# A change to a kernel

A Trainium2 kernel in Tile. Each change is traced through the code before it is run; then its result is given, and at the end why.

## The inputs

From the reference program:

~~~python
D_MODEL = 1024
BATCH = 1
SEQ = 1024
DEPTH = 2
DEC_BATCH = 8
DEC_SEQ = 8
PAST_LEN = 8192
PAGE_SIZE = 128
N_PAIRS = DEPTH // 2
A_WIDTH = D_MODEL // 2
CONV_WIDTH = 3
B_WIDTH = D_MODEL // 2
HEAD_SIZE = 64
B_HEADS = B_WIDTH // HEAD_SIZE
DECAY_LORA = 64
AAA_LORA = 64
C_WIDTH = D_MODEL // 2
POOL_WINDOWS = (2, 4, 8, 16)
POOL_GROUPS = len(POOL_WINDOWS)
POOL_GROUP_DIM = C_WIDTH // POOL_GROUPS
POOL_HIST = max(POOL_WINDOWS) - 1
D_WIDTH = D_MODEL // 2
CHUNK = 128
D_GROUPS = 4
D_GROUP_DIM = D_WIDTH // D_GROUPS
SHIFT_COLS = 3 * B_WIDTH + DECAY_LORA + AAA_LORA
EVEN_COLS = 4 * A_WIDTH + SHIFT_COLS + B_WIDTH
ODD_COLS = 2 * C_WIDTH + 3 * D_WIDTH
RMS_EPS = 1e-6
LN_EPS = 1e-5
GN_EPS = 64e-5
kernel_name = "hybrid_conv_rwkv7_pool_chunkmlp_step"
_drawn_inputs = setup_inputs
def setup_inputs(seed: int = 0) -> dict:
    key = jax.random.key(seed)
    ks = jax.random.split(key, 32)
    nrm = lambda i, shape, s=1.0: s * jax.random.normal(ks[i], shape, jnp.float32)
    return {
        "x_prompt": nrm(0, (BATCH, SEQ, D_MODEL)),
        "x_sample": nrm(1, (DEC_BATCH, DEC_SEQ, D_MODEL)),
        "state_conv": nrm(2, (N_PAIRS, DEC_BATCH, CONV_WIDTH - 1, A_WIDTH)),
        "state_shift": nrm(3, (N_PAIRS, DEC_BATCH, SHIFT_COLS)),
        "state_wkv": nrm(4, (N_PAIRS, DEC_BATCH, B_HEADS, HEAD_SIZE, HEAD_SIZE), 0.3),
        "state_pool": nrm(5, (N_PAIRS, DEC_BATCH, POOL_HIST, C_WIDTH)),
        "norm_w": 1.0 + nrm(6, (DEPTH, D_MODEL), 0.1),
        "final_norm_w": 1.0 + nrm(7, (D_MODEL,), 0.1),
        "w_in_even": nrm(8, (N_PAIRS, D_MODEL, EVEN_COLS), D_MODEL ** -0.5),
        "conv_w": nrm(9, (N_PAIRS, CONV_WIDTH, A_WIDTH), CONV_WIDTH ** -0.5),
        "shift_mu": jax.random.uniform(ks[10], (N_PAIRS, SHIFT_COLS), jnp.float32),
        "w0": 0.5 + nrm(11, (N_PAIRS, B_WIDTH), 0.5),
        "w2": nrm(12, (N_PAIRS, DECAY_LORA, B_WIDTH), 0.5 * DECAY_LORA ** -0.5),
        "a0": nrm(13, (N_PAIRS, B_WIDTH), 0.1),
        "a2": nrm(14, (N_PAIRS, AAA_LORA, B_WIDTH), 0.5 * AAA_LORA ** -0.5),
        "k_k": 0.85 + nrm(15, (N_PAIRS, B_WIDTH), 0.1),
        "k_a": 1.0 + nrm(16, (N_PAIRS, B_WIDTH), 0.1),
        "r_k": nrm(17, (N_PAIRS, B_HEADS, HEAD_SIZE), 0.1),
        "gn_g": 1.0 + nrm(18, (N_PAIRS, B_WIDTH), 0.1),
        "gn_b": nrm(19, (N_PAIRS, B_WIDTH), 0.01),
        "w_out_even": nrm(20, (N_PAIRS, A_WIDTH + B_WIDTH, D_MODEL), (A_WIDTH + B_WIDTH) ** -0.5),
        "w_in_odd": nrm(21, (N_PAIRS, D_MODEL, ODD_COLS), D_MODEL ** -0.5),
        "pool_w": nrm(22, (N_PAIRS, POOL_GROUPS, POOL_GROUP_DIM, POOL_GROUP_DIM), POOL_GROUP_DIM ** -0.5),
        "pool_scale": 1.0 + nrm(23, (N_PAIRS, C_WIDTH), 0.1),
        "v_ln_g": 1.0 + nrm(24, (N_PAIRS, D_WIDTH), 0.1),
        "v_ln_b": nrm(25, (N_PAIRS, D_WIDTH), 0.01),
        "spatial_w": nrm(26, (N_PAIRS, D_GROUPS, CHUNK, CHUNK), CHUNK ** -0.5),
        "spatial_b": 1.0 + nrm(27, (N_PAIRS, D_GROUPS, CHUNK), 0.1),
        "w_out_odd": nrm(28, (N_PAIRS, C_WIDTH + D_WIDTH, D_MODEL), (C_WIDTH + D_WIDTH) ** -0.5),
    }
def setup_inputs(seed=0):
    import zlib
    import numpy as np
    out = dict(_drawn_inputs(seed))
    spreads = {}
    factors = {'gn_b': 8.0, 'v_ln_b': 5.621}
    for name, (base, spread) in spreads.items():
        noise = np.random.default_rng([zlib.crc32(name.encode()), seed]).standard_normal(out[name].shape)
        drawn = base * np.exp(spread * noise) if base else spread * noise
        out[name] = __import__('jax').numpy.asarray(drawn.astype(out[name].dtype))
    for name, factor in factors.items():
        out[name] = (out[name] * factor).astype(out[name].dtype)
    return out
~~~

## The kernel

This version passes the check below. Parts that the changes do not touch are left out, as marked.

~~~python
import numpy as np
import concourse.bass as bass
import concourse.tile as tile
from concourse import mybir
F32 = mybir.dt.float32
F32R = mybir.dt.float32r
AF = mybir.ActivationFunctionType
ALU = mybir.AluOpType
AX = mybir.AxisListType
PSUM = bass.MemoryType.PSUM
DRAM = bass.MemoryType.DRAM
KT = 8
RB = 10
# ... lines 14 to 19 stand in the diff
PV = {}
_o = 0
for _n, _w in (("norm0", 8), ("norm1", 8), ("normf", 8), ("mu", 13), ("k_k", 4), ("k_a", 4), ("r_k", 4),
               ("a0", 4), ("gn_g", 4), ("gn_b", 4), ("cw0", 4), ("cw1", 4), ("cw2", 4),
               ("pscale", 4), ("ln_g", 4), ("ln_b", 4), ("w0", 4)):
# ... lines 25 to 29 left out
for _n, _w in (("ident", 128), ("mG", 128), ("mGm", 128), ("mGs", 128), ("half", 1), ("halfm", 1), ("bd", 2),
# ... lines 31 to 34 left out
def constants():
# ... lines 36 to 40 left out
    put("ident", np.eye(128))
    j = np.arange(64)
    si, ti = (i % 64)[:, None], j[None]
    half = np.where(i < 64, -0.5, 1.0)[:, None]
    g = np.concatenate([half * (si < ti), half * (si <= ti)], 1)
    put("mG", g)
    put("mGm", np.roll(g, 64, 0))
    put("mGs", g * np.tile(si // 8 == ti // 8, (1, 2)))
# ... lines 49 to 60 left out
def build(nc, tc, a):
    from contextlib import ExitStack
    ctx = ExitStack()
    ctx.enter_context(tc.manual_schedule(engines={mybir.EngineType.PE}))
    def pool(name, bufs=1, space=None, es=ctx, **kw):
        if space is not None:
            kw["space"] = space
        return es.enter_context(tc.tile_pool(name=name, bufs=bufs, **kw))
    def mk(p, shape, name, bufs=1, dt=F32):
        return p.tile(list(shape), dt, name=name, tag=name, bufs=bufs)
    V, A, G, PE = nc.vector, nc.scalar, nc.gpsimd, nc.tensor
    mm, tt, stt = PE.matmul, V.tensor_tensor, V.scalar_tensor_tensor
    act = A.activation
    cpool = pool("const")
    wpool = pool("w")
    pd = pool("pd", space=PSUM)
# ... lines 77 to 82 left out
    def P(name, j):
        o, w = PV[name]
        return pv[:, o + j:o + j + 1]
    ident = C("ident")
    nhalf = mk(cpool, [128, 8], "nhalf")
    G.memset(nhalf, 0.5)
    nc.scalar.dma_start(pv, a["pv"])
    A.mul(nhalf, nhalf, -1.0)
    a0h = mk(cpool, [128, 4], "a0h")
    V.tensor_scalar(a0h, pv[:, PV["a0"][0]:PV["a0"][0] + 4], 0.5, None, ALU.mult)
    w0h = mk(cpool, [128, 4], "w0h")
    V.tensor_scalar(w0h, pv[:, PV["w0"][0]:PV["w0"][0] + 4], 0.5, None, ALU.mult)
    kah = mk(cpool, [128, 4], "kah")
    V.tensor_scalar(kah, pv[:, PV["k_a"][0]:PV["k_a"][0] + 4], 0.5, None, ALU.mult)
    kah1 = mk(cpool, [128, 4], "kah1")
    V.tensor_scalar(kah1, pv[:, PV["k_a"][0]:PV["k_a"][0] + 4], -0.5, 1.0, ALU.mult, ALU.add)
    kkbd = mk(cpool, [128, 4, 2], "kkbd")
# ... lines 100 to 103 left out
    G.memset(go_on, 1.0)
    G.memset(go_on[:, ::64], 0.0)
    onesc = mk(cpool, [128, 2], "onesc")
    G.memset(onesc, 1.0)
    urgent = tc.high_priority
# ... lines 109 to 111 left out
    def weight(src):
        out = []
        for q in range(2):
            raw = mk(wpool, [128, 4, 128], "wraw", 4)
            with tc.issue_after(first["x"].pop(0) if len(first["x"]) > 1 else first["x"][0]):
                nc.sync.dma_start(raw, src[:, 4 * q:4 * q + 4, :])
            hi = mk(wpool, [128, 4, 128], "whi", WB, F32R)
            lo = mk(wpool, [128, 4, 128], "wlo", WB, F32R)
            with tc.high_priority():
                A.copy(hi, raw)
                tt(lo, raw, hi.bitcast(F32), ALU.subtract)
# ... lines 123 to 135 stand in the diff
            step(x)
    def finish():
        while streams:
            step(min(streams, key=lambda x: x[0]))
    def product(ps, w, h, c0, n):
        for k in range(KT):
            wh, wl = w[k // 4]
            hh, hl = h[k]
            mm(ps, wh[:, k % 4, :], hh[:, c0:c0 + n], start=k == 0, stop=False)
            mm(ps, wh[:, k % 4, :], hl[:, c0:c0 + n], start=False, stop=False)
            mm(ps, wl[:, k % 4, :], hh[:, c0:c0 + n], start=False, stop=k == KT - 1)
            if k in (3, 7):
                half_done()
    def split_to(hi, lo, x):
        A.copy(hi, x)
        tt(lo, x, hi.bitcast(F32), ALU.subtract)
    def token_rstd(acc, n, ms, psp, pname, pb=2):
        ng = (n + 127) // 128
        ss = mk(psp, [128, 512], pname, pb)
        for g in range(ng):
            t = min(128, n - 128 * g)
            mm(ss[:t, g:g + 1], acc[:, 128 * g:128 * g + t], onesc[:, 0:1], start=True, stop=True)
        for g, k, t in ((0, n // 128, 128), (n // 128, 1, n % 128)):
            if t:
                V.tensor_scalar(ms[:t, g:g + k], ss[:t, g:g + k], 1.0 / 1024, RMS_EPS, ALU.mult, ALU.add)
                G.tensor_tensor(ms[:t, g:g + k], ms[:t, g:g + k], nhalf[:t, 0:k], ALU.pow)
    def spread_rstd(ms, n, sp, psp, pname, dname="d", rstd=None, pb=2):
# ... lines 163 to 165 left out
        for g, k, t in ((0, n // 128, 128), (n // 128, 1, n % 128)):
            if t:
                V.tensor_copy(rx[:t, g:g + k, :], ms[:t, g:g + k].unsqueeze(2).broadcast_to([t, k, 128]))
        for g in range(ng):
            t = min(128, n - 128 * g)
            PE.transpose(rt[:, 128 * g:128 * g + t], rx[:t, g, :], ident[:t, :t])
        if rstd is None:
            rstd = mk(sp, [128, 384], "rms_r", 1)
        A.copy(rstd[:, :n], rt[:, :n])
        return rstd
# ... lines 176 to 179 left out
    rw = pool("rw", es=l0)
    pc = pool("pc", 4, space=PSUM, es=l0)
    spare = [1, 0, 0]
    def psum_d(n):
        t = mk(pc, [128, 512], "pp", 4) if spare and spare.pop() else mk(pd, [128, 512], "dn", 2)
        return t[:, :n]
# ... lines 186 to 189 left out
    V.tensor_scalar(kkn_, pv[:, PV["k_k"][0]:PV["k_k"][0] + 4], -1.0, None, ALU.mult)
# ... lines 191 to 194 left out
    G.memset(pcarry, 0.0)
    def raw_h(B):
        n, c0 = B.n, B.c0
        acc, h, xs = mk(cpool, [128, 384], "acc"), [], []
        for q in range(3):
            t = mk(rw, [128, 8, 128], "GT", 6).rearrange("p a b -> p (a b)")
            for k in range(3 * q, min(3 * q + 3, KT)):
# ... lines 202 to 205 left out
                A.mul(hi[:, :n], x, P("norm0", k))
                stt(lo[:, :n], x, P("norm0", k), hi.bitcast(F32)[:, :n], ALU.mult, ALU.subtract)
                h.append((hi, lo))
                xs.append(x)
                if k == 1:
                    first["x"] = [getattr(ld, "ins", ld)]
        first["x"].append(getattr(ld, "ins", ld))
        with tc.issue_after(getattr(ld, "ins", ld)):
            nc.sync.dma_start(cst, a["cst"])
        for k, x in enumerate(xs):
            if k == 0:
                sqi = act(acc[:, :n], x, AF.Square)
            else:
                sq = tmp()
                sqi = act(sq[:, :n], x, AF.Square)
                tt(acc[:, :n], acc[:, :n], sq[:, :n], ALU.add)
        with tc.issue_after(getattr(sqi, "ins", sqi)):
            nc.scalar.dma_start(wa2, a["wa2"])
            nc.scalar.dma_start(shst, a["shift"])
            nc.scalar.dma_start(cvst, a["conv"])
# ... lines 226 to 237 stand in the diff
        acc = mk(cpool, [128, 384], "acc")
        for k in range(KT):
            x = mk(ev, [128, 384], "x", 6)
            nc.sync.dma_start(x[:, :n], a["xT"][k, :, c0:c0 + n])
            if k == 0:
                act(acc[:, :n], x[:, :n], AF.Square)
            else:
                sq = mk(ev, [128, 384], "d", 1)
                act(sq[:, :n], x[:, :n], AF.Square)
                tt(acc[:, :n], acc[:, :n], sq[:, :n], ALU.add)
        B.acc = acc
    def rms_token(B):
        B.ms0 = mk(ev, [128, 4], "rms_m", 2)
        token_rstd(B.acc, B.n, B.ms0, pd, "dn")
    def rms_spread(B):
        B.rstd = spread_rstd(B.ms0, B.n, ev, pd, "dn")
    def rms_h(B):
        n, c0 = B.n, B.c0
        h = []
        for k in range(KT):
            x = mk(ev, [128, 384], "x", 6)
            nc.sync.dma_start(x[:, :n], a["xT"][k, :, c0:c0 + n])
            with urgent():
                stt(x[:, :n], x[:, :n], P("norm0", k), B.rstd[:, :n], ALU.mult, ALU.mult)
            hi = mk(ring, [128, 384], "hi", RB, F32R)
            lo = mk(ring, [128, 384], "lo", RB, F32R)
            with urgent():
                split_to(hi[:, :n], lo[:, :n], x[:, :n])
            h.append((hi, lo))
# ... lines 267 to 277 stand in the diff
        else:
            A.copy(q[:, 1:1 + n], ps)
        if B.i == 0:
            G.memset(q[:, 0:1], 0.0)
        else:
            G.tensor_copy(q[:, 0:1], carry[:, j:j + 1])
        d = mk(ev, [128, 384], "d", 1)
        tt(d[:, :n], q[:, 0:n], q[:, 1:1 + n], ALU.subtract)
        if B.i == 0:
            tt(d[:, 0:65:8], shst[:, j, :], q[:, 1:66:8], ALU.subtract)
            G.tensor_copy(shout[:, j, 0:8], q[:, 8:65:8])
        if B.i < 2:
            G.tensor_copy(carry[:, j:j + 1], q[:, n:n + 1])
# ... lines 291 to 315 stand in the diff
        for p in range(4):
            w = weight(a["win0"][29 + p])
            ps = psum_d(n)
            product(ps, w, h, 0, n)
            z = mk(ev, [128, 384], "yst", 2)
            if B.i == 0:
                tt(z[:, :n], ps, B.rstd, ALU.mult)
            act(z[:, :n], z[:, :n] if B.i == 0 else ps, AF.Silu)
            nc.sync.dma_start(B.sz[:, p, :n], z[:, :n])
    def mixer_a(B, h, js):
# ... lines 326 to 329 left out
        def part(t):
            w = weight(a["win0"][t])
            ps = psum_d(n)
            product(ps, w, h, 0, n)
            return ps
        for j in js:
            ps = part(8 + j)
            ac = mk(ev, [128, 384], "ma", 3)
            with urgent():
                if smp:
                    tt(ac[:, :n], ps, B.rstd2, ALU.mult)
                else:
                    A.copy(ac[:, :n], ps)
# ... lines 343 to 345 left out
            with urgent():
                G.tensor_copy(up[:, 0:2], pcarry[:, j, :])
                tt(up[:, 2:2 + npr], ps[:, s0:], ac[:, s0:n], ALU.mult)
                if smp:
                    us = mk(ev, [128, 8, 10], "us", 1)
                    G.tensor_copy(us[:, :, 0:2], cvst[:, j])
                    v8 = lambda x: x.rearrange("p (b t) -> p b t", b=8)
                    tt(us[:, :, 2:10], v8(ps[:, 0:64]), v8(ac[:, 0:64]), ALU.mult)
                A.mul(cv[:, s0:n], up[:, 2:2 + npr], P("cw2", j))
                stt(cv[:, s0:n], up[:, 1:1 + npr], P("cw1", j), cv[:, s0:n], ALU.mult, ALU.add)
                stt(cv[:, s0:n], up[:, 0:npr], P("cw0", j), cv[:, s0:n], ALU.mult, ALU.add)
                G.tensor_copy(pcarry[:, j, :], up[:, npr:npr + 2])
                if B.i == 2:
                    G.tensor_copy(cvout[:, j, 8, :], up[:, npr:npr + 2])
                if smp:
                    c8 = v8(cv[:, 0:64])
                    A.mul(c8, us[:, :, 2:10], P("cw2", j))
                    stt(c8, us[:, :, 1:9], P("cw1", j), c8, ALU.mult, ALU.add)
                    stt(c8, us[:, :, 0:8], P("cw0", j), c8, ALU.mult, ALU.add)
                    G.tensor_copy(cvout[:, j, 0:8, :], us[:, :, 8:10])
            ps = part(12 + j)
            sz = mk(ev, [128, 384], "ma", 3)
            with urgent():
                if smp:
                    tt(cv[:, :n], cv[:, :n], B.rstd, ALU.mult)
                    tt(sz[:, :n], ps, B.rstd, ALU.mult)
# ... lines 372 to 380 left out
    XTs = [mk(rw, [128, 8, 64], f"xt{q}") for q in range(3)]
    state = {"SV": None}
    go_on8 = XTs[0].rearrange("p a b -> p (a b)")[:, 0:256]
    G.memset(go_on8, 1.0)
    G.memset(go_on8[:, ::8], 0.0)
    def tmp(name="tm", bufs=3):
        return mk(rw, [128, 512], name, bufs)
    def pp():
        return mk(pc, [128, 512], "pp", 4)
    def big4(name="iv"):
        return mk(rw, [128, 32, 32], name, 2)
    def v3(x, n=4):
        return x.rearrange("p (a b) -> p a b", a=n)
    def of_half(x, e, how="(p e) s t -> e s p t"):
        return x.rearrange(how, e=2)[e]
    def rwkv_begin(B):
# ... lines 397 to 399 left out
        B.ng = (n - s0) // 128
        B.gl = ([(0, 64, None)] if smp else []) + [(s0 + 128 * g, 128, g) for g in range(B.ng)]
        B.i0 = 1 if smp else 0
        B.nch = 2 * B.ng + B.i0
        B.PC = mk(rw, [128, 6, 4], "PC", 2)
        B.GT, B.BK, B.AR, B.XT = {}, {}, {}, {}
        B.bon = mk(dr, [128, 4, 384], f"bn{B.i}")
        B.vd = mk(dr, [384, 512], f"vd{B.i}")
        B.yr = mk(dr, [128, 4, 384], f"yr{B.i}")
        B.dl = mk(dr, [B.nch, 8, 64, 64], f"dl{B.i}")
    def rwkv_prep(B, t0, T, g):
        cols = slice(t0, t0 + T)
        nc_ = 8 if g is None else 2
        ng_ = 1 if g is None else 2
        Lc = T // nc_
        BK = B.BK[g] = mk(units, [128, 4, 2, 2, 64], "BK", 3)
        AR = B.AR[g] = mk(units, [128, 4, 2, 2, 64], "AR", 3)
        sb, sk, sa, sr = (X[:, :, 0:ng_, q, :] for X in (BK, AR) for q in (0, 1))
        def c4(x):
            return x.rearrange("p a (c s) -> p a c s", c=nc_)
        if g is None:
            m4 = lambda x: x[:, :, 0, :].rearrange("p a (c s) -> p a c s", c=8)
# ... lines 422 to 432 stand in the diff
            act(ta[:, s], ap[:, s], AF.Tanh, bias=a0h[:, p:p + 1], scale=0.5)
# ... lines 434 to 454 stand in the diff
        c4p = lt[:, :4 * T].rearrange("p (a c s) -> p a c s", a=4, c=nc_)
# ... lines 456 to 464 stand in the diff
        kkn = tmp("kkn", 1)[:, :4 * T]
# ... lines 466 to 472 stand in the diff
            act(kp[:, s], ta[:, s], AF.Identity, scale=kah[:, p:p + 1], bias=kah1[:, p:p + 1])
        tt(v3(kp), v3(kp), B.KS[:, :, cols], ALU.mult)
        stt(ta, ta, 1.0, kkn, ALU.add, ALU.mult)
        def scaled(x, q):
            x = x.rearrange("p (a c s) -> p a c s", a=4, c=nc_)
            if g is None:
                tt(m4((sb, sk)[q]), x, iP, ALU.mult)
            else:
# ... lines 481 to 495 stand in the diff
            for p in range(4):
                for e in range(2):
                    r = slice(64 * e, 64 * e + 64)
                    mm(gp[e][:, p * 128:(p + 1) * 128], BK[r, p, c, :, :].rearrange("p a s -> p (a s)"),
                       AR[r, p, c, :, :].rearrange("p a s -> p (a s)"), start=True, stop=True)
            for e in range(2):
                tt(GT[:, e::2, :], v3(gp[e]), m[e].unsqueeze(1).broadcast_to([128, 4, 128]), ALU.mult)
            B.GT[ci] = GT
            i = 0 if g is None else B.i0 + ci
            if g is None:
                nc.gpsimd.dma_start(B.dl[i].rearrange("h s t -> s h t"), GT[0:64, :, 0:64])
# ... lines 507 to 533 stand in the diff
        Q = 2 * n8
        Lb = big4()
        for (t0, T, g) in B.gl:
            lo, k = (0, 1) if g is None else (i0 + 2 * g, 2)
# ... lines 538 to 541 left out
        X = big4()
        G.memset(X[:Q], 0.0)
        G.memset(X[:Q].rearrange("p a b -> p (a b)")[:, 0:1024:33], 1.0)
        prod = mk(rw, [128, 256], "prod")
        for q in range(31):
# ... lines 547 to 551 left out
            tt(o, o, pr, ALU.add)
# ... lines 553 to 556 left out
        V.tensor_copy(Xn[:n8], X[:n8].rearrange("p k i -> p i k"))
        B.dn = mk(dr, [nch, 8, 32, 32], f"dn{B.i}")
        nc.gpsimd.dma_start(B.dn.rearrange("i h k t -> (i h) k t"), Xn[:n8])
    def rwkv_merge(B, g):
# ... lines 561 to 567 stand in the diff
        i = 2 * g + B.i0
# ... lines 569 to 575 stand in the diff
                j = 4 * c + p
                for e in range(2):
                    mm(qps[64 * e + 32:64 * e + 64, j * 32:j * 32 + 32],
                       B.GT[2 * g + c][64 * e:64 * e + 32, 2 * p + e, 32:64], X11[64 * e:64 * e + 32, j, :],
                       start=True, stop=True)
        qs = mk(rw, [128, 8, 32], "qs", 1)
# ... lines 582 to 588 stand in the diff
                r = slice(64 * e + 32, 64 * e + 64)
                mm(xps[64 * e:64 * e + 32, j * 32:j * 32 + 32], qs[r, j, :], XT[r, j, 32:64], start=True, stop=True)
        for e in range(2):
            r = slice(64 * e, 64 * e + 32)
            A.copy(XT[r, :, 32:64], v3(xps[r, 0:256], 8))
        for c in range(2):
            for e in range(2):
                r = slice(64 * e, 64 * e + 64)
                A.copy(B.GT[2 * g + c][r, e::2, 0:64], B.AR[g][r, :, c, 0, :])
    def vload(B, dst, l0_, e):
        nc.sync.dma_start(dst, B.vd[l0_:l0_ + 64, 256 * e:256 * e + 256].rearrange("s (p v) -> s p v", p=4))
# ... lines 600 to 602 left out
    def sample_parts(B):
        t = big4("i4").rearrange("p a b -> p (a b)")
        bkT, UV = v3(t[:, 0:512], 8), v3(t[:, 512:1024], 8)
        for e in range(2):
            vload(B, UV[64:128, e::2, :], 0, e)
        bps = pp()
        for p in range(4):
            PE.transpose(bps[:, p * 128:(p + 1) * 128], B.BK[None][:, p, 0, :, :].rearrange("p a s -> p (a s)"), ident)
        A.mul(bkT, v3(bps, 8), C("half"))
        return bkT, UV
    def chunk_parts(B, g, c):
# ... lines 614 to 616 left out
        bps = [pp(), pp()]
        for p in range(4):
            for e in range(2):
                r = slice(64 * e, 64 * e + 64)
                PE.transpose(bps[e][:, p * 64:(p + 1) * 64], B.BK[g][r, p, c, :, :].rearrange("p a s -> p (a s)"),
                             ident[r, r])
        for e in range(2):
            A.mul(bkT[:, :, e, :], v3(bps[e][:, 0:256]), C("halfm" if e else "half"))
        return bkT, UV
    def group_norm(yp, T):
        y3 = v3(yp[:T], 8)
        sm = mk(rw, [128, 8], "gsm", 1)
        V.tensor_reduce(sm[:T], y3, AX.X, ALU.add)
        V.tensor_scalar(sm[:T], sm[:T], 1.0 / 64, None, ALU.mult)
        yc = tmp("yc", 2)
        yc3 = v3(yc[:T], 8)
        tt(yc3, y3, sm[:T].unsqueeze(2).broadcast_to([T, 8, 64]), ALU.subtract)
        sq = tmp("iP", 1)
        act(sq[:T], yc[:T], AF.Square)
        vs = mk(rw, [128, 8], "gvs", 1)
        V.tensor_reduce(vs[:T], v3(sq[:T], 8), AX.X, ALU.add)
        V.tensor_scalar(vs[:T], vs[:T], 1.0 / 64, GN_EPS, ALU.mult, ALU.add)
        G.tensor_tensor(vs[:T], vs[:T], nhalf[:T], ALU.pow)
        tt(yc3, yc3, vs[:T].unsqueeze(2).broadcast_to([T, 8, 64]), ALU.mult)
        return yc
    def group_out(B, yc, t0, T):
        bz = tmp()[:, :4 * T]
        nc.sync.dma_start(v3(bz), B.bon[:, :, t0:t0 + T])
        z = tmp()[:, :4 * T]
        nc.sync.dma_start(v3(z), B.sz[:, :, t0:t0 + T])
        ft = pp()
        if T == 64:
            for p in range(4):
                PE.transpose(ft[:, p * T:(p + 1) * T], yc[:T, p * 128:(p + 1) * 128], ident[:T, :T])
        else:
            for c in range(2):
                for p in range(4):
                    for e in range(2):
                        r, q = slice(64 * e, 64 * e + 64), p * T + 64 * c
                        j = (4 * c + p) * 64
                        mm(ft[r, q:q + 64], yc[r, j:j + 64], ident[r, r], start=True, stop=True)
        y = tmp("iP", 1)[:, :4 * T]
        for p in range(4):
            s = slice(p * T, (p + 1) * T)
            act(y[:, s], ft[:, s], AF.Identity, scale=P("gn_g", p), bias=P("gn_b", p))
        tt(y, y, bz, ALU.add)
        tt(y, y, z, ALU.mult)
        nc.sync.dma_start(B.yr[:, :, t0:t0 + T], v3(y))
    def rwkv_chunk(B, g, c, parts, yps):
        l0_ = B.gl[g + B.i0][0] + 64 * c
        XT, AR, GT = B.XT[g], B.AR[g], B.GT[2 * g + c]
# ... lines 668 to 671 left out
        if SV is None:
            SV = mk(rw, [128, 4, 2, 64], "SV", 2)
            for e in range(2):
                G.memset(SV[half[e], :, e, :], 0.0)
        if (g, c) == (0, 0):
            vload2(B, SV, l0_)
        def cols(p, q=0):
            return slice(q + 64 * p, q + 64 * p + 64)
        rps = mk(pc, [128, 512], "pch", 1)
        for p, e in heads:
            mm(rps[half[e], cols(p)], GT[:, 2 * p + e, 0:64], SV[:, p, e, :], start=True, stop=True)
        RH = mk(rw, [128, 4, 64], "RH", 1)
        A.copy(RH, v3(rps[:, 0:256]))
# ... lines 685 to 704 stand in the diff
            s3 = v3(sps[half[e], 0:256])
            tt(s3, s3, SV[half[e], :, e, :], ALU.add)
            tt(SVn[half[e], :, e, :], s3, B.PC[half[e], 2 * g + c, :].unsqueeze(2).broadcast_to([64, 4, 64]), ALU.mult)
        if not last:
# ... lines 709 to 713 left out
    def rwkv_sample(B):
        GT, AR = B.GT[4], B.AR[None]
        def s0(p):
            t = tmp()
            nc.sync.dma_start(t, a["wkv"][2 * p:2 * p + 2].rearrange("e k b v -> (e k) (b v)"))
            return v3(t, 8)
        ab = mk(rw, [128, 8, 128], "GT", 6).rearrange("k (p e) (q t) -> k p e q t", e=2, q=2)
        G.memset(ab, 0.0)
        for e in range(2):
            A.copy(ab[64 * e:64 * e + 64, :, e], AR[64 * e:64 * e + 64, :, 0])
# ... lines 724 to 735 stand in the diff
            for o in range(2):
                v, t = slice(64 * o, 64 * o + 64), slice(8 * o, 8 * o + 8)
                for e in range(2):
                    x = ra[u][v, :, :, e, :, t]
                    A.copy(r1[0:64, 4 * u + e:4 * u + 4:2].rearrange("v p (b t) -> v p b t", b=4)[:, :, :, t],
# ... lines 741 to 781 stand in the diff
            for e in range(2):
                tt(v3(exs[e], 8), UV[:, 2 * p + e:2 * p + e + 1, :].broadcast_to([128, 8, 64]),
                   C("bmask").unsqueeze(2).broadcast_to([128, 8, 64]), ALU.mult)
            for e in range(2):
                mm(sp[64 * e:64 * e + 64], bkT[:, 2 * p + e, :], exs[e], start=True, stop=True)
            tt(S0, v3(sp, 8), S0, ALU.add)
            tt(S0, S0, B.PCs[:, p, :].unsqueeze(2).broadcast_to([128, 8, 64]), ALU.mult)
            nc.sync.dma_start(a["wkvs"][2 * p:2 * p + 2].rearrange("e k b v -> (e k) b v"), S0)
    def out_proj0(B, norms={}):
# ... lines 791 to 793 left out
        for k in range(KT):
# ... lines 795 to 799 left out
            h.append((hi, lo))
        acc = None
        for t in range(8):
            if t in norms:
                norm1(norms[t])
            w = weight(a["wout0"][t])
            ps = psum_d(n)
            product(ps, w, h, 0, n)
# ... lines 808 to 811 left out
            with urgent():
                tt(x[:, :n], ps, x[:, :n], ALU.add)
                if t == 0:
                    acc = mk(cpool, [128, 384], "acc")
                    act(acc[:, :n], x[:, :n], AF.Square)
                else:
                    sq = mk(ev, [128, 384], "d", 1)
                    act(sq[:, :n], x[:, :n], AF.Square)
                    tt(acc[:, :n], acc[:, :n], sq[:, :n], ALU.add)
# ... lines 821 to 823 left out
        late.append((B, acc))
# ... lines 825 to 832 left out
    for i in range(3):
        B = Blk()
        B.i, (B.c0, B.n) = i, BLK[i]
        Bs.append(B)
# ... lines 837 to 840 left out
    def recur(B):
        merged = [0]
        B.done = 0
        def merge():
            for t0, T, g in B.gl:
# ... lines 846 to 875 stand in the diff
        return merge(), chain()
    def prep(B, before=None):
# ... lines 878 to 904 stand in the diff
    rms_token(b2)
    mixer_a(b1, hs[1], (1, 2))
# ... lines 907 to 919 stand in the diff
    nc.scalar.dma_start(a["shout"], shout)
    nc.scalar.dma_start(a["cvout"], cvout)
    l0.close()
    hp = pool("hp", es=ctx, reuse_waits="tile")
# ... lines 924 to 928 left out
    def norm1(B):
        n, c0 = B.n, B.c0
        r = spread_rstd(B.ms, n, hp, pl, "pl", "rx", pb=PLB)
        for k in range(KT):
            x = mk(hp, [128, 384], "xn", 3)
            nc.sync.dma_start(x[:, :n], x1dr[(B.i, k)][:, :n])
            stt(x[:, :n], x[:, :n], P("norm1", k), r[:, :n], ALU.mult, ALU.mult)
            split_to(*h1[B.i][k], x[:, :n])
    out_proj0(b2, {1: b0, 2: b1})
    l0r.close()
    e1p = pool("e1p", es=l1, side="right", reuse_waits="tile")
    plst = mk(e1p, [128, 4, 8, 15], "plst")
    nc.scalar.dma_start(plst, a["poolst"])
    pw = mk(e1p, [128, 4, 128], "pw")
    nc.scalar.dma_start(pw, a["pool_w"])
    ws = mk(e1p, [128, 4, 128], "ws")
    nc.scalar.dma_start(ws, a["spT"])
    wss = mk(e1p, [64, 4, 64], "wss")
    G.memset(wss, 0.0)
# ... lines 948 to 951 left out
    cb = mk(e1p, [128, 4, 128], "cb")
    nc.scalar.dma_start(cb, a["spb"].partition_broadcast(128))
    cbs = mk(e1p, [128, 4, 64], "cbs")
    for b in range(8):
        G.tensor_copy(cbs[:, :, 8 * b:8 * b + 8], cb[:, :, 0:8])
    ones = mk(e1p, [128, 128], "ones")
    G.memset(ones, 1.0)
    lng = mk(e1p, [64, 512], "lng")
    nc.scalar.dma_start(lng, a["ln_g"].partition_broadcast(64))
    lnb = mk(e1p, [64, 512], "lnb")
    nc.scalar.dma_start(lnb, a["ln_b"].partition_broadcast(64))
    def dense1(src, h, evac, bs=None):
        w = weight(src)
        for B in bs or Bs:
            ps = psum_d(B.n)
            product(ps, w, h[B.i], 0, B.n)
            with urgent():
                evac(B, ps)
    def big():
        return mk(e1p, [128, NT], "big", 10)
    vt = [big() for g in range(4)]
    def v_in(gs, bs):
        for g in gs:
            dense1(a["win1"][12 + g], h1, lambda B, ps: A.copy(vt[g][:, B.c0:B.c0 + B.n], ps), bs)
    v_in((0,), (b0,))
    late_rstd(pl, "pl", PLB)
    v_in((0,), (b1,))
    with urgent():
        norm1(b2)
    v_in((1,2), (b0, b1))
    v_in((0, 1,2), (b2,))
    v_in((3,), Bs)
    ps = mk(pl, [128, 512], "pl", None)
    mm(ps, ones, ws.rearrange("p g t -> p (g t)"), start=True, stop=True)
    for g in range(4):
        stt(cb[:, g, :], ps[:, g * 128:(g + 1) * 128], P("ln_b", g), cb[:, g, :], ALU.mult, ALU.add)
    ps = mk(pl, [128, 512], "pl", None)
    mm(ps[:, 0:256], ones[0:64], wss.rearrange("p g t -> p (g t)"), start=True, stop=True)
    for g in range(4):
        stt(cbs[:, g, :], ps[:, g * 64:(g + 1) * 64], P("ln_b", g), cbs[:, g, :], ALU.mult, ALU.add)
    MX = [big() for g in range(4)]
    def ln_a(ti):
        T, c0 = (64, 0) if ti == 0 else (128, 64 + 128 * (ti - 1))
# ... lines 995 to 1007 stand in the diff
            tt(vn, vh[:64], lng, ALU.mult)
            tt(vn, vn, lnb, ALU.add)
            nc.sync.dma_start(a["vout"], vn)
        return T, c0, vh
    def ln_b(T, c0, vh):
        mp = mk(pl, [128, 512], "pl", None)
# ... lines 1014 to 1029 stand in the diff
        cz = big()
        dense1(a["win1"][4 + g], h1, lambda B, ps: act(cz[:, B.c0:B.c0 + B.n], ps, AF.Silu))
        ep = mk(e1p, [128, 15 + 1024], "ep", 1)
        es = mk(e1p, [128, 8, 23], "es", 1)
        G.memset(ep[:, 0:15], 0.0)
        G.tensor_copy(es[:, :, 0:15], plst[:, g])
        def evp(B, ps):
            if B.i == 0:
                A.copy(es[:, :, 15:23], ps[:, 0:64].rearrange("p (b t) -> p b t", b=8))
                A.copy(ep[:, 15:15 + 256], ps[:, 64:320])
            else:
                A.copy(ep[:, 15 + B.c0 - 64:15 + B.c0 - 64 + B.n], ps)
        dense1(a["win1"][g], h1, evp)
        return cz, ep, es
    def windows(g, ep, es):
        G.tensor_copy(plo[:, g, 0:8, :], es[:, :, 8:23])
        G.tensor_copy(plo[:, g, 8, :], ep[:, 1024:1039])
        wp, wsm = ep, es
        for lv in range(g + 1):
            d = 1 << lv
            f = 2 * d - 1
            w2_ = mk(e1p, [128, 15 + 1024], "wp", 2)
            tt(w2_[:, f:], wp[:, f:], wp[:, f - d:1039 - d], ALU.add)
            s2_ = mk(e1p, [128, 8, 23], "wsm", 2)
            tt(s2_[:, :, f:], wsm[:, :, f:], wsm[:, :, f - d:23 - d], ALU.add)
# ... lines 1055 to 1057 left out
        stt(pl_[:, 64:], wp[:, 15:], 1.0 / w, ep[:, 15:], ALU.mult, ALU.subtract)
        t16 = mk(e1p, [128, 16], "t16", 1)
# ... lines 1060 to 1062 left out
        stt(pl_[:, 0:64].rearrange("p (b t) -> p b t", b=8), wsm[:, :, 15:], 1.0 / w, es[:, :, 15:],
            ALU.mult, ALU.subtract)
        return pl_
    def pool_out(g, cz, pl_):
        yc = big()
        y1.append(yc)
        for B in Bs:
            ps = mk(pl, [128, 512], "pl", None)[:, :B.n]
            mm(ps, pw[:, g, :], pl_[:, B.c0:B.c0 + B.n], start=True, stop=True)
# ... lines 1072 to 1078 stand in the diff
            pool_out(*last)
        last = g, cz, windows(g, ep, es)
    for g in range(4):
        if g == 0:
            pool_out(*last)
        def evz(B, ps):
            z = mk(e1p, [128, 384], "dz", 2)
# ... lines 1086 to 1095 left out
        y1.append(MX[g])
        dense1(a["win1"][8 + g], h1, evu, (b1, b2, b0))
    nc.scalar.dma_start(a["plout"], plo)
    x2 = [big() for t in range(8)]
    accs = [mk(e1p, [128, 384], f"acc2_{i}") for i in range(3)]
    def evo(t, B, ps):
        x = mk(e1p, [128, 384], "x1s", 2)
        nc.sync.dma_start(x[:, :B.n], x1dr[(B.i, t)][:, :B.n])
        xx = x2[t][:, B.c0:B.c0 + B.n]
        tt(xx, ps, x[:, :B.n], ALU.add)
        acc = accs[B.i]
        if t == 0:
            act(acc[:, :B.n], xx, AF.Square)
        else:
            sq = mk(e1p, [128, 384], "sq1", 2)
            act(sq[:, :B.n], xx, AF.Square)
            tt(acc[:, :B.n], acc[:, :B.n], sq[:, :B.n], ALU.add)
    def final_token(B):
        B.msf = mk(e1p, [128, 4], "rms_m", 2)
        token_rstd(accs[B.i], B.n, B.msf, pl, "pl", PLB)
    def final(B):
        r = spread_rstd(B.msf, B.n, hp, pl, "pl", "rx", pb=PLB)
        s = slice(B.c0, B.c0 + B.n)
        for k in range(KT):
            y = x2[k][:, s]
            stt(y, y, P("normf", k), r[:, :B.n], ALU.mult, ALU.mult)
            nc.sync.dma_start(a["yT"][k, :, s], y)
    for t in range(8):
        dense1(a["wout1"][t], yhl, lambda B, ps: evo(t, B, ps), (b1, b2))
    for t in range(8):
        for B, x, y in ((b1, 1, 2), (b2, 4, 6)):
# ... lines 1127 to 1130 left out
        dense1(a["wout1"][t], yhl, lambda B, ps: evo(t, B, ps), (b0,))
    final_token(b0)
    final(b0)
# ... lines 1134 to 1139 left out
def layout(i):
# ... lines 1141 to 1148 left out
    ar["win0"] = wt(f("w_in_even")[0])
# ... lines 1150 to 1170 left out
    ar["ln_b"] = f("v_ln_b")[0]
# ... lines 1172 to 1199 left out
~~~

## The check

Each version is built for the chip and then run in the instruction-level simulator with its race detector on. The run must end, and the outputs must be finite and agree with the reference within bounds. A version can fail by a data race, a semaphore race, a deadlock, NaN or inf, wrong values, a read of memory that it has not written, or a refusal by the build. The simulator fills memory that was never written with NaN and refuses most reads of bytes that still belong to an earlier tile. Tile gives a tile its slot at its first write; tiles of one tag take their slots in the order in which the code first writes them, while other ready work may be reordered; a deadlock over slots is found when the kernel is built. The race detector takes semaphore waits and drains, with what follows from them, as order. Queue order serves between TensorE's matmuls and transposes, except in the row-tile case below; on another engine it does not order a compute instruction's write after an earlier compute instruction's read, whatever the distance. It also counts as data races, when nothing orders them, two engines on one PSUM bank and 32-partition quadrant, reads included; two matmuls from different row tiles of one tiling mode into one bank and quadrant; and two Pool instructions in which different Q7 cores both read or both write the same 16 partitions, the cores being counted from each operand's start partition. A wait on an engine's compute instruction covers its earlier compute instructions. Most reads of SBUF or PSUM bytes last written under another tensor's name are refused, padding included.

## Change 1, to the kernel above

~~~diff
--- before.py
+++ after.py
@@ -14,6 +14,9 @@
 WB = 4
 PLB = 6
 NT = 1088
+AHEAD = 6000
+D = (1, 3, 5, 1)
+PLAN = {"sample": 62, "prep": (27, 93, 159), "recur": (81, 148, 213)}
 BLK = ((0, 320), (320, 384), (704, 384))
 KAPPA = float(np.exp(-0.5))
 RMS_EPS, LN_EPS, GN_EPS = 1e-6, 1e-5, 64e-5
@@ -123,13 +126,15 @@
             out.append((hi, lo))
         return out
     streams, halves = [], [0]
-    def weave(gen, after=0, rate=1.0):
-        streams.append([halves[0] + after, rate, gen])
+    def weave(gen, at):
+        streams.append([at, gen])
     def step(x):
-        with tc.high_priority():
-            if next(x[2], 0) is not None:
-                streams.remove(x)
-        x[0] += x[1]
+        with tc.high_priority(AHEAD):
+            d = next(x[1], None)
+        if d is None:
+            streams.remove(x)
+        else:
+            x[0] += d
     def half_done():
         halves[0] += 1
         while streams and (x := min(streams, key=lambda x: x[0]))[0] <= halves[0]:
@@ -226,12 +231,12 @@
         B.ms0 = mk(ev, [128, 4], "rms_m", 2)
         def rstd():
             token_rstd(acc, n, B.ms0, pc, "pp", 4)
-            yield
+            yield 1
             spread_rstd(B.ms0, n, ev, pc, "pp", "d", XTs[2].rearrange("p a b -> p (a b)"), 4)
             B.rstd = XTs[2].rearrange("p a b -> p (a b)")[:, :n]
             B.rstd2 = XTs[1].rearrange("p a b -> p (a b)")[:, :n]
             act(B.rstd2, B.rstd, AF.Square)
-        weave(rstd(), 1)
+        weave(rstd(), 3)
         return h
     def rms_stat(B):
         n, c0 = B.n, B.c0
@@ -267,11 +272,13 @@
         return h
     class Blk:
         pass
-    def shift_tile(B, j, h):
+    def shift_product(B, j, h):
+        w = weight(a["win0"][16 + j])
+        ps = psum_d(B.n)
+        product(ps, w, h, 0, B.n)
+        return ps
+    def shift_tile(B, j, ps):
         n = B.n
-        w = weight(a["win0"][16 + j])
-        ps = psum_d(n)
-        product(ps, w, h, 0, n)
         q = mk(ev, [128, 385], "q", 2)
         if B.i == 0:
             tt(q[:, 1:1 + n], ps, B.rstd, ALU.mult)
@@ -291,25 +298,29 @@
         else:
             G.tensor_copy(shout[:, j, 8:9], q[:, n:n + 1])
         return q, d
-    def shifted(B, j, h, out):
+    def shifted(B, j, ps, out):
         with urgent():
-          q, d = shift_tile(B, j, h)
-          stt(out, d[:, :B.n], P("mu", j), q[:, 1:1 + B.n], ALU.mult, ALU.add)
+            q, d = shift_tile(B, j, ps)
+            stt(out, d[:, :B.n], P("mu", j), q[:, 1:1 + B.n], ALU.mult, ALU.add)
     def in_proj_qkv(B, h):
         n = B.n
         B.S28 = mk(ev, [128, 384], "s28")
-        shifted(B, 12, h, B.S28[:, :n])
+        ps = shift_product(B, 12, h)
+        ps4 = shift_product(B, 4, h) if B.i == 0 else None
+        shifted(B, 12, ps, B.S28[:, :n])
         B.tw = mk(ev, [64, 384], "tw")
         act(B.tw[:, :n], B.S28[0:64, :n], AF.Tanh)
         B.KS = mk(units, [128, 4, 384], "KS")
         B.R = mk(units, [128, 4, 384], "R")
         B.Vt = mk(units, [128, 4, 384], "V")
         for p in range(4):
-            shifted(B, 4 + p, h, B.KS[:, p, :n])
-        for p in range(4):
-            shifted(B, p, h, B.R[:, p, :n])
-        for p in range(4):
-            shifted(B, 8 + p, h, B.Vt[:, p, :n])
+            if p or ps4 is None:
+                ps4 = shift_product(B, 4 + p, h)
+            shifted(B, 4 + p, ps4, B.KS[:, p, :n])
+        for p in range(4):
+            shifted(B, p, shift_product(B, p, h), B.R[:, p, :n])
+        for p in range(4):
+            shifted(B, 8 + p, shift_product(B, 8 + p, h), B.Vt[:, p, :n])
     def in_proj_bz(B, h):
         n = B.n
         B.sz = mk(dr, [128, 4, 384], f"zd{B.i}")
@@ -422,11 +433,20 @@
         else:
             m4 = lambda x: x
         g4 = lambda x: x.rearrange("p (a c s) -> p a c s", a=4, c=ng_)
+        sq = tmp("kkn", 1)[:, :4 * T]
+        act(v3(sq), B.KS[:, :, cols], AF.Square)
         ap, lw = pp(), pp()
         for p in range(4):
             s = slice(p * T, (p + 1) * T)
             mm(ap[:, s], wa2[64:128, p * 128:(p + 1) * 128], B.S28[64:128, cols], start=True, stop=True)
             mm(lw[:, s], wa2[0:64, p * 128:(p + 1) * 128], B.tw[:, cols], start=True, stop=True)
+        yield D[0]
+        ssp = pp()
+        for p in range(4):
+            mm(ssp[:T, 2 * p:2 * p + 2], sq[:, p * T:(p + 1) * T], kkbd[:, p, :], start=True, stop=True)
+        rna = mk(rw, [128, 8], "rn", 2)
+        V.tensor_scalar(rna[:T], ssp[:T, 0:8], 1e-24, None, ALU.max)
+        G.tensor_tensor(rna[:T], rna[:T], nhalf[:T], ALU.pow)
         ta = mk(rw, [128, 512], "ta", 1)[:, :4 * T]
         for p in range(4):
             s = slice(p * T, (p + 1) * T)
@@ -434,21 +454,11 @@
         def slot(e, q):
             r = slice(64 * e, 64 * e + 64)
             return r, BK[r, :, :, q ^ e, :]
-        sq = tmp("kkn", 1)[:, :4 * T]
-        act(v3(sq), B.KS[:, :, cols], AF.Square)
-        ssp = pp()
-        for p in range(4):
-            mm(ssp[:T, 2 * p:2 * p + 2], sq[:, p * T:(p + 1) * T], kkbd[:, p, :], start=True, stop=True)
-        rna = mk(rw, [128, 8], "rn", 2)
-        V.tensor_scalar(rna[:T], ssp[:T, 0:8], 1e-24, None, ALU.max)
-        G.tensor_tensor(rna[:T], rna[:T], nhalf[:T], ALU.pow)
-        yield
         lt = tmp()
         for p in range(4):
             s = slice(p * T, (p + 1) * T)
             act(lt[:, s], lw[:, s], AF.Tanh, bias=w0h[:, p:p + 1], scale=0.5)
         V.tensor_scalar(lt[:, :4 * T], lt[:, :4 * T], 1.0, None, ALU.add)
-        yield
         V.tensor_tensor_scan(lt[:, :4 * T], go_on8 if g is None else go_on, lt[:, :4 * T], 0.0, ALU.mult, ALU.add)
         Pp = mk(rw, [128, 520], "Pp", 1)[:, :4 * nc_ * (Lc + 1)].rearrange("p (a c s) -> p a c s", a=4, c=nc_)
         G.memset(Pp[:, :, :, 0:1], 1.0)
@@ -456,9 +466,9 @@
         act(Pp[:, :, :, 1:], c4p, AF.Exp, scale=-0.5 * KAPPA)
         iP = tmp("iP", 1)[:, :4 * T].rearrange("p (a c s) -> p a c s", a=4, c=nc_)
         act(iP, c4p, AF.Exp, scale=0.5 * KAPPA)
-        yield
         x = tmp()
         A.copy(v3(x[:T], 8), rna[:T].unsqueeze(2).broadcast_to([T, 8, 64]))
+        yield D[1]
         rT = pp()
         for p in range(4):
             PE.transpose(rT[:, p * T:(p + 1) * T], x[:T, p * 128:(p + 1) * 128], ident[:T, :T])
@@ -466,7 +476,6 @@
         for p in range(4):
             stt(v3(kkn)[:, p, :], rT[:, p * T:(p + 1) * T], kkn_[:, p:p + 1], B.KS[:, p, cols], ALU.mult, ALU.mult)
         kv4 = kkn.rearrange("p (a c s) -> p a c s", a=4, c=nc_)
-        yield
         kp = tmp()[:, :4 * T]
         for p in range(4):
             s = slice(p * T, (p + 1) * T)
@@ -481,15 +490,13 @@
                 for e in range(2):
                     r, o = slot(e, q)
                     tt(o, x[r], iP[r], ALU.mult)
-        yield
+        tt(m4(sa), kv4, Pp[:, :, :, 0:Lc], ALU.mult)
         scaled(ta, 0)
-        tt(m4(sa), kv4, Pp[:, :, :, 0:Lc], ALU.mult)
-        yield
         scaled(kp, 1)
         tt(m4(sr), c4(B.R[:, :, cols]), Pp[:, :, :, 1:], ALU.mult)
         m = [C("mGs")] * 2 if g is None else [C("mG"), C("mGm")]
         for c in range(ng_):
-            yield
+            yield D[2 + c]
             ci = 4 if g is None else 2 * g + c
             gp = [pp(), pp()]
             GT = mk(rw, [128, 8, 128], "GT", 6)
@@ -507,27 +514,26 @@
             else:
                 for e in range(2):
                     nc.gpsimd.dma_start(of_half(B.dl[i], e), GT[64 * e:64 * e + 64, e::2, 0:64])
-        yield
         if g is None:
             B.PCs = mk(rw, [128, 4, 8], "PCs")
             V.tensor_copy(B.PCs, Pp[:, :, :, Lc])
         else:
             V.tensor_copy(B.PC[:, 2 * g:2 * g + 2].rearrange("k c p -> k p c"), Pp[:, :, :, Lc])
-        yield
         for p in range(4):
             stt(v3(kp)[:, p, :], v3(kp)[:, p, :], P("r_k", p), B.R[:, p, cols], ALU.mult, ALU.mult)
+        yield 1
+        vps = pp()
+        for p in range(4):
+            PE.transpose(vps[:T, p * 128:(p + 1) * 128], B.Vt[:, p, cols], ident)
+        vt = tmp()
+        A.copy(vt[:T].rearrange("t (e p v) -> t p e v", e=2, p=4), vps[:T].rearrange("t (p e v) -> t p e v", e=2, p=4))
+        nc.sync.dma_start(B.vd[cols, :], vt[:T])
+        yield 1
         bon = pp()
         mm(bon[:, :4 * T], C("bd128"), kp, start=True, stop=True)
         bv = tmp()[:, :4 * T]
         tt(v3(bv), B.Vt[:, :, cols], v3(bon[:, :4 * T]), ALU.mult)
         nc.sync.dma_start(B.bon[:, :, cols], v3(bv))
-        yield
-        vps = pp()
-        for p in range(4):
-            PE.transpose(vps[:T, p * 128:(p + 1) * 128], B.Vt[:, p, cols], ident)
-        vt = tmp()
-        A.copy(vt[:T].rearrange("t (e p v) -> t p e v", e=2, p=4), vps[:T].rearrange("t (p e v) -> t p e v", e=2, p=4))
-        nc.sync.dma_start(B.vd[cols, :], vt[:T])
     def rwkv_inverse(B):
         nch, i0 = B.nch, B.i0
         n8 = nch * 8
@@ -561,7 +567,7 @@
         if g is None:
             t = B.XT[None] = XTs[2]
             nc.sync.dma_start(t[0:64], B.dl[0].rearrange("h k t -> k h t"))
-            yield
+            yield 1
             return
         XT = B.XT[g] = XTs[g]
         X11 = mk(rw, [128, 8, 32], "x11", 1)
@@ -569,7 +575,7 @@
         for e in range(2):
             nc.sync.dma_start(X11[64 * e:64 * e + 32], B.dn[i:i + 2].rearrange("i (p e) u s -> e u (i p) s", e=2)[e])
             nc.sync.dma_start(XT[64 * e:64 * e + 64], B.dl[i:i + 2].rearrange("i (p e) k t -> e k (i p) t", e=2)[e])
-        yield
+        yield 1
         qps = pp()
         for c in range(2):
             for p in range(4):
@@ -582,7 +588,7 @@
         for e in range(2):
             r = slice(64 * e + 32, 64 * e + 64)
             A.copy(qs[r], v3(qps[r, 0:256], 8))
-        yield
+        yield 1
         xps = pp()
         for j in range(8):
             for e in range(2):
@@ -685,20 +691,20 @@
         for p, e in heads:
             mm(yps[half[e], cols(p, 256 * c)], AR[half[e], p, c, 1, :], SV[half[e], p, e, :],
                start=p == 0, stop=False, skip_group_check=True)
-        yield
+        yield 1
         ups = mk(pc, [128, 512], "pch", 1)
         for p, e in heads:
             mm(ups[half[e], cols(p)], XT[half[e], 4 * c + p, :], RH[half[e], p, :], start=True, stop=True)
         for e in range(2):
             A.copy(UV[half[e], :, e, :], v3(ups[half[e], 0:256]))
-        yield
+        yield 1
         sps = mk(pc, [128, 512], "pch", 1)
         for p, e in heads:
             mm(sps[half[e], cols(p)], bkT[:, p, e, :], UV[:, p, e, :], start=True, stop=True)
         for p, e in heads:
             mm(yps[half[e], cols(p, 256 * c)], GT[:, 2 * p + e, 64:128], UV[:, p, e, :], start=False, stop=True,
                skip_group_check=True)
-        yield
+        yield 1
         SVn = mk(rw, [128, 4, 2, 64], "SV", 2)
         last = (g, c) == (B.ng - 1, 1)
         for e in range(2):
@@ -724,12 +730,12 @@
         ra = [pp(), pp()]
         ra = [x.rearrange("v (p b e q t) -> v p b e q t", p=2, b=4, e=2, q=2) for x in ra]
         for p in range(4):
-            yield
+            yield 1
             S0 = s0(p)
             for b in range(4):
                 mm(ra[p // 2][:, p % 2, b], S0[:, 2 * b:2 * b + 2, :].rearrange("k b v -> k (b v)"),
                    ab[:, p, :, :, 16 * b:16 * b + 16], start=True, stop=True)
-        yield
+        yield 1
         r1 = v3(tmp(), 8)
         ys = v3(mk(rw, [128, 256], "prod"))
         for u in range(2):
@@ -741,41 +747,41 @@
                            x[:, :, :, 0, :])
                     A.copy(ys[64 * e:64 * e + 64, 2 * u:2 * u + 2].rearrange("v p (b t) -> v p b t", b=4)[:, :, :, t],
                            x[:, :, :, 1, :])
-        yield
+        yield 1
         bkT, UV = sample_parts(B)
         G.memset(UV[0:64], 0.0)
-        yield
+        yield 1
         rq = pp()
         for hd in range(8):
             o = rq[0:64, hd * 64:hd * 64 + 64]
             mm(o, r1[0:64, hd, :], ident[0:64, 0:64], start=True, stop=False)
             mm(o, GT[:, hd, 0:64], UV[:, hd, :], start=False, stop=True)
-        yield
+        yield 1
         r2 = v3(tmp(), 8)
         A.copy(r2[0:64], v3(rq[0:64], 8))
         for _ in rwkv_merge(B, None):
-            yield
+            yield 1
         up = pp()
         XT = B.XT[None]
         for hd in range(8):
             mm(up[0:64, hd * 64:hd * 64 + 64], XT[0:64, hd, :], r2[0:64, hd, :], start=True, stop=True)
         A.copy(UV[0:64], v3(up[0:64], 8))
-        yield
+        yield 1
         yps = pp()
         for hd in range(8):
             p, e = divmod(hd, 2)
             mm(yps[64 * e:64 * e + 64, p * 64:p * 64 + 64], UV[:, hd, :], GT[:, hd, 64:128], start=True, stop=True)
         tt(ys, v3(yps[:, 0:256]), ys, ALU.add)
-        yield
+        yield 1
         yt = pp()
         for p in range(4):
             PE.transpose(yt[0:64, p * 128:(p + 1) * 128], ys[:, p, :], ident)
         yc = group_norm(yt, 64)
         for _ in range(6):
-            yield
+            yield 1
         group_out(B, yc, 0, 64)
         for p in range(4):
-            yield
+            yield 1
             S0 = s0(p)
             sp = pp()
             exs = [tmp(), tmp()]
@@ -846,30 +852,30 @@
                 if g is not None:
                     yield from rwkv_merge(B, g)
                     merged[0] += 1
-                    yield
+                    yield 1
         def chain():
             while not merged[0]:
-                yield
+                yield 1
             parts, last = chunk_parts(B, 0, 0), None
             for g in range(B.ng):
                 while merged[0] <= g:
-                    yield
+                    yield 1
                 yps = mk(pc, [128, 512], "py", 1)
                 for c in range(2):
                     nx = None
                     if (g, c) != (B.ng - 1, 1):
                         nx = chunk_parts(B, g + c, 1 - c)
                     yield from rwkv_chunk(B, g, c, parts, yps)
-                    yield
+                    yield 1
                     if last is not None:
                         group_out(B, *last)
                         last = None
                     parts = nx
                 last = group_norm(yps, 128), B.gl[g + B.i0][0], 128
                 B.done += 1
-                yield
+                yield 1
             for _ in range(3):
-                yield
+                yield 1
             group_out(B, *last)
             for p in range(4):
                 ydr[(B.i, 4 + p)] = B.yr[:, p, :]
@@ -878,27 +884,27 @@
         rwkv_begin(B)
         for q, x in enumerate(B.gl):
             while before is not None and before.done < min(q + 1, before.ng):
-                yield
+                yield 1
             yield from rwkv_prep(B, *x)
-            yield
+            yield 1
         rwkv_inverse(B)
     b0, b1, b2 = Bs
     hs.append(raw_h(b0))
     for p in range(4):
         V.tensor_scalar(kkbd[:, p, :], C("bd"), kk2[:, p:p + 1], None, ALU.mult)
-    weave(prep(b0), 27, 0.5)
+    weave(rwkv_sample(b0), PLAN["sample"])
+    for B, before in ((b0, None), (b1, b0), (b2, b1)):
+        weave(prep(B, before), PLAN["prep"][B.i])
+        for x in recur(B):
+            weave(x, PLAN["recur"][B.i])
     rwkv_in(b0)
     rms_stat(b1)
     mixer_a(b0, hs[0], (0,))
     rms_token(b1)
     mixer_a(b0, hs[0], (1, 2))
     rms_spread(b1)
-    weave(rwkv_sample(b0), 2)
     mixer_a(b0, hs[0], (3,))
     hs.append(rms_h(b1))
-    for x in recur(b0):
-        weave(x, 4)
-    weave(prep(b1, b0), 27, 0.5)
     rwkv_in(b1)
     rms_stat(b2)
     mixer_a(b1, hs[1], (0,))
@@ -907,13 +913,8 @@
     rms_spread(b2)
     mixer_a(b1, hs[1], (3,))
     hs.append(rms_h(b2))
-    for x in recur(b1):
-        weave(x, 8)
-    weave(prep(b2, b1), 27, 0.5)
     rwkv_in(b2)
     mixer_a(b2, hs[2], range(4))
-    for x in recur(b2):
-        weave(x, 4, 0.9)
     out_proj0(b0)
     out_proj0(b1)
     finish()
@@ -995,13 +996,13 @@
         ps = mk(pl, [128, 512], "pl", None)
         for g in range(4):
             PE.transpose(ps[:T, g * 128:(g + 1) * 128], vt[g][:, c0:c0 + T], ident)
-        st6 = mk(e1p, [128, 6], "st6", 2)
+        st6 = mk(e1p, [128, 6], "st6", 4)
         V.bn_stats(st6[:T], ps[:T])
-        mv = mk(e1p, [128, 2], "mv", 2)
+        mv = mk(e1p, [128, 2], "mv", 4)
         V.bn_aggr(mv[:T], st6[:T])
         V.tensor_scalar(mv[:T, 1:2], mv[:T, 1:2], LN_EPS, None, ALU.add)
         G.tensor_tensor(mv[:T, 1:2], mv[:T, 1:2], nhalf[:T, 0:1], ALU.pow)
-        vh = mk(e1p, [128, 512], "vh", 2)
+        vh = mk(e1p, [128, 512], "vh", 4)
         V.tensor_scalar(vh[:T], ps[:T], mv[:T, 0:1], mv[:T, 1:2], ALU.subtract, ALU.mult)
         if ti == 0:
             vn = mk(e1p, [64, 512], "vn")
@@ -1014,16 +1015,17 @@
         for g in range(4):
             rhs = wss[:, g, :] if T == 64 else ws[:, g, :]
             mm(mp[:, g * T:(g + 1) * T], vh[:T, g * 128:(g + 1) * 128], rhs, start=True, stop=True)
+        for g in range(4):
             c = cbs if T == 64 else cb
             stt(MX[g][:, c0:c0 + T], mp[:, g * T:(g + 1) * T], P("ln_g", g), c[:, g, :], ALU.mult, ALU.add)
     def layer_norm():
-        last = None
-        for ti in range(10):
-            nx = ln_a(ti) if ti < 9 else None
-            yield
-            if last:
-                ln_b(*last)
+        last = []
+        for q in range(6):
+            nx = [ln_a(ti) for ti in range(2 * q, min(2 * q + 2, 9))]
+            for x in last:
+                ln_b(*x)
             last = nx
+            yield 4
     y1, yhl = [], {}
     plo = mk(e1p, [128, 4, 9, 15], "plo")
     def pool_in(g):
@@ -1072,7 +1074,7 @@
             s = slice(B.c0, B.c0 + B.n)
             stt(yc[:, s], ps, P("pscale", g), cz[:, s], ALU.mult, ALU.mult)
     last = None
-    weave(layer_norm(), 1)
+    weave(layer_norm(), halves[0] + 1)
     for g in range(4):
         cz, ep, es = pool_in(g)
         if last:
~~~

### Trace

1. The diff, hunk by hunk.
- Constants: `AHEAD`, `D`, `PLAN` are new.
- `weave`/`step`: a stream now carries an absolute half count, and each yield gives the advance.
- `raw_h`: `rstd()` is woven at 3 instead of 1.
- `shift_product` is split off; for b0 two products run before the first `shifted`. Tag `dn` (2).
- `rwkv_prep`: reordered; touches `kkn`, `pp` (4), `tm` (3), `iP` (1).
- Merge, chunk, sample, recur: yields become `yield 1`.
- Main sequence: all streams are registered at the start.
- `ln_a`: `st6`, `mv`, `vh` go to 4 buffers. `ln_b`: matmuls first, then `stt`.
- `layer_norm`: two tiles a step, `yield 4`. It touches `pl`, `vh` and, by lifetime, `big` (10).

2. Does b0 read `B.rstd` before it exists? Product 12 makes halves 1 and 2, product 4 makes 3 and 4. At 3 `token_rstd` runs and `yield 1` sets 4; at 4 `spread_rstd` runs and assigns `B.rstd`. `shifted(B, 12, ps, ...)` comes after both. `spare = [1, 0, 0]` pops 0, 0, 1, so ps12 and ps4 take the two `dn` slots and the third product takes `pp`. Closed.

3. Is the prep data there? Thirteen shift products give 26 halves, four for `in_proj_bz` give 8, and 16 A tiles give 32: 66 per block. Prep starts at 27, 93 = 66+27 and 159 = 132+27, each after the last V tile. `KS`, `S28` and `tw` are written by then. The moved `act(v3(sq), B.KS...)` reads written bytes.

4. Prep b0 by hand. Group None: 27, 28, 31, 36, 37, 38. Group 0: 39, 40, 43, 48, 49, 50, 51. Group 1: 52, 53, 56, 61, 62, 63, 64. `rwkv_inverse` is at 65. Sample starts at 62 and needs `B.GT[4]`, made at 36. Its `rwkv_merge(B, None)` is at 70, after the inverse, and overwrites `XTs[2]` after the last b0 `rstd` reader, just after half 64. Closed.

5. Can PSUM `pp` run out? `ra` holds two from 63 to 67. Prep then needs one `vps` at 63 and one `bon` at 64. Three are live only in prep's second step (`ap`, `lw`, `ssp`), at 53 or 94, when `ra` is not live. Closed.

6. Sample ends at 83. Recur b0 starts at 81: merge at 81, 82, 83, and chain's first chunk at 83. In `streams` the sample precedes the chain, so it finishes first. `exs` and `S0` take all three `tm` slots at 80 to 83, when prep holds none. Chain b0 sets `done` = 1 at 91 and 2 at 100; prep b1 asks at 93 and 106. Chain b1 sets 1, 2, 3 at 158, 167, 176; prep b2 asks at 159, 172, 185. All are met.

7. Does `iP` (1 buffer) close a cycle? Prep b1 writes it at 94 and reads it at 97; `group_out` of b0 at 96 wants it for `y`. The `ft` matmuls before it need only `yc`, and no PE work up to `rT` reads `y`. `bz`, `z` and `x` fill `tm`; `x` is released by the `rT` transposes, which frees a slot for `kp`. `scaled` then releases `iP`. ACT and VectorE work may be reordered, so this closes. At 163 the same holds, with `ft`, two `bps` and `rT` making four `pp`.

8. `GT` (6): b0 has five and `ab` makes six. b1's first is at 102, after b0's last read at 99. `BK`/`AR` (3): b1's writes at 97, 110, 123 follow the release of None, group 0 and group 1. `KS`, `R`, `V`: b0's last read is at 64, b1's first write near 68. Closed.

9. `out_proj0(b0)` begins at half 198 and reads `ydr` of b0, set at 104. b1's entry is set at 180, before 214. `finish()` drains b2. Closed.

10. `layer_norm`: q = 0..4 takes tiles (0,1), (2,3), (4,5), (6,7), (8); q = 5 takes none and runs `ln_b(8)`. Two old and two new `vh` make four, matching 4. `mp` and `ps` fit in six `pl`. The values are right.

11. How long do the four `vt` tiles live? The transposes `vt[g][:, c0:c0 + T]` of tile 8 are the last readers. Formerly the steps ran at relative halves 1, 2, ..., so tile 8 was read at 9. Now they run at 1, 5, 9, 13, 17, so tile 8 is read at 17. `pool_in(0)` has two `dense1` calls of six halves, 12 in all, so the old reads fell inside it and the new last one falls inside `pool_in(1)`.

12. `big` at that place, in the order of first writes: `vt` 4, `cz` of g=0, `MX` 4 (first written at half 5). Then `windows(0, ...)` returns `pl_`, which is NT wide. `pool_in(1)` next writes its own `cz` in the evacuation after half 14. Without `pl_` that is the tenth tile; with `pl_` in `big` it is the eleventh. The line that allocates `pl_` is among 1055 to 1057, left out.

13. What follows if it is the eleventh? The `act(cz[...])` evacuations of b0 and b1 wait for a `vt` slot. `psum_d` gives `dn`, two buffers. They hold the results of halves 13-14 and 15-16. The b2 product needs a third `dn` slot for its first matmul. PE is under `manual_schedule`, so the tile 8 transposes, woven in after that product's k = 3, cannot pass it. PE waits for `dn`, `dn` for `cz`, `cz` for `vt`, and `vt` for PE: a cycle at build.

14. The printed lifetimes bear on `pl_`. At g=3, before `pool_out(2)` ends, there are `MX` 4, `yc` 3, `cz` 2: nine without `pl_`, exactly ten with it. The old start, `vt` 4 + `MX` 4 + `cz` + `pl_`, is also exactly ten. This is consistent with `pl_` being a `big` tile but does not prove it.

15. Space: `vh` grows by 4096 bytes and `st6`/`mv` slightly. Pools that stay open are partly left out, so the total cannot be formed.

16. Weighing: the recurrence streams close on every count. The exposed place is `yield 4`, which moves the last `vt` read past the first write of the second `cz`. If `pl_` shares `big`, as the size 10 suggests, the builder should find a slot deadlock; if not, the kernel should pass. The forecast leans to the deadlock, with real uncertainty from the omitted line.

Verdict before the run: it deadlocks (chance of passing: 42 in 100).

### Result

The version deadlocked.

~~~text
DeadlockException: Deadlock detected!
Tile x1s_11885 (needed by I-11886, InstDMACopy from kernel.py::1105) is waiting for a slot of tag 'x1s' (without tag= or offset=, a tile's tag is its name) of pool 'e1p' (bufs=2); all of that tag's slots are held by x1s_11815, x1s_11844.
Tile es_10572 (needed by I-10574, InstTensorCopy from kernel.py::1037) is waiting for a slot of tag 'es' (without tag= or offset=, a tile's tag is its name) of pool 'e1p' (bufs=1); all of that tag's slots are held by es_10351.
Tile whi_10483 (needed by I-10485, InstTensorCopy from kernel.py::124) is waiting for a slot of tag 'whi' (without tag= or offset=, a tile's tag is its name) of pool 'w' (bufs=4); all of that tag's slots are held by whi_10187, whi_10193, whi_10356, whi_10362.
Tile wraw_10697 (needed by I-10698, InstDMACopy from kernel.py::120) is waiting for a slot of tag 'wraw' (without tag= or offset=, a tile's tag is its name) of pool 'w' (bufs=4); all of that tag's slots are held by wraw_10481, wraw_10487, wraw_10575, wraw_10581.
Tile big_10184 (needed by I-10266, InstActivation from kernel.py::1033) is waiting for a slot of tag 'big' (without tag= or offset=, a tile's tag is its name) of pool 'e1p' (bufs=10); all of that tag's slots are held by big_10178, big_9384, big_9385, big_9386, big_9387, big_9863, big_9864, big_9865, big_9866, big_9868.
Tile ep_10571 (needed by I-10573, InstMemset from kernel.py::1036) is waiting for a slot of tag 'ep' (without tag= or offset=, a tile's tag is its name) of pool 'e1p' (bufs=1); all of that tag's slots are held by ep_10350.
Tile dn_10293 (needed by I-10294, InstMatmult from kernel.py::149) is waiting for a slot of tag 'dn' (without tag= or offset=, a tile's tag is its name) of pool 'pd' (bufs=2); all of that tag's slots are held by dn_10197, dn_10267.
If the tiles on a line above must be live at the same time, raise bufs= for their tag or give some of them another tag.
  line 1198, in kernel: with tile.TileContext(nc) as tc:
~~~

## Trying a fix

Steps 11 to 13 found this: `big_10184` at line 1033 is the second `cz`, all ten `big` slots are held, and `dn_10293` at line 149 is the matmul of b2 that blocks tile 8's transposes. `yield 4` must shrink; 2 puts tile 8's read back at 9.

~~~diff
--- before.py
+++ after.py
@@ -1026,5 +1026,5 @@
                 ln_b(*x)
             last = nx
-            yield 4
+            yield 2
     y1, yhl = [], {}
     plo = mk(e1p, [128, 4, 9, 15], "plo")
~~~

The steps now fall at relative halves 1, 3, 5, 7, 9 and 11, so every `vt` read is in the PE order before `pool_in(1)` starts at 12, and four `big` slots come free without its products. Two tiles a step still use four `vh` and at most six `pl`, whose releases wait on no PE work behind the write that needs the slot. The build had not ended, so wrong values, a race or a misread in the rearranged recurrence could still show. Chance of passing: 83 in 100.

The patched version passed the check.

The run confirms that `yield 2` ends the cycle and that nothing it hid fails the check; the patched version was not run on a chip. It cures the fault and adds no dependency. It gives up half the spacing between steps, and keeps two tiles a step and the four-buffer tags. By the code `yield 3` would also do, with the last `vt` read at 13, before the evacuation after 14, but it was not tried.

## Why change 1 failed

The rule is the one stated for the check: slots go to first writes in code order, and a cycle over them stops the build. PE keeps its written order through `manual_schedule`, so a transpose that frees a slot cannot pass a product that waits for it. Before the change, one tile a step put the last `vt` read at relative half 9, inside `pool_in(0)`.

On a chip. The build stops while the instructions are being ordered, so no program exists and nothing reaches a chip.

The trace in hindsight. Steps 11 to 13 decided it, and the cause is the real one.

- Step 5, "`ra` holds two from 63 to 67": a tile takes its slot at its first write, and `ra[1]` is first written by the matmuls of p = 2 at 65, so two slots are held only from 65.
- Step 8, "after b0's last read at 99": the last `GT` read of b0 is at 98, in the part with `GT[:, 2 * p + e, 64:128]`; 99 only forms `SVn`.
- Step 8, "b1's first write near 68": that write is `S28`; `KS` is first written after half 70.
- Step 14, "is also exactly ten": the old order read `vt` last at 9 and wrote `pl_` after 12, so those ten were never forced live together; the forced count is nine.

Steps 12 to 14 rested on the omitted allocation of `pl_`. The tenth holder, `big_10178`, numbered just before `big_10184`, makes it likely that `pl_` is a `big` tile. The patched version's pass supports the conclusions of steps 2 to 10.

To carry over. When a woven stream's pacing changes under a fixed PE order, find the half where it last reads each shared-tag tile and compare it with the first write that needs that slot. If the read sits behind a product that itself waits on the blocked evacuation, the build deadlocks.
